# A change to a kernel

A Trainium2 kernel in raw Bass. Each change is traced through the code before it is run; then its result is given, and at the end why.

## The inputs

From the reference program:

~~~python
D_MODEL = 1024
BATCH = 1
SEQ = 512
DEPTH = 2
DEC_BATCH = 8
DEC_SEQ = 1
PAST_LEN = 4096
PAGE_SIZE = 128
N_EVEN = (DEPTH + 1) // 2
N_ODD = DEPTH // 2
POOL_WINDOWS = (2, 4, 8, 16)
POOL_GROUPS = len(POOL_WINDOWS)
POOL_WIDTH = D_MODEL // 2
POOL_GW = POOL_WIDTH // POOL_GROUPS
POOL_BUF = max(POOL_WINDOWS) - 1
MLSTM_HEADS = 4
MLSTM_WIDTH = D_MODEL // 2
MLSTM_HEAD_DIM = MLSTM_WIDTH // MLSTM_HEADS
MLSTM_CHUNK = 128
MIX_WIDTH = POOL_WIDTH + MLSTM_WIDTH
IN_AB = POOL_WIDTH + 4 * MLSTM_WIDTH + 2 * MLSTM_HEADS
S5_GROUP_WIDTH = 16
S5_GROUPS = D_MODEL // S5_GROUP_WIDTH
S5_STATE = 64
S5_CHUNK = 128
S5_DT_MIN = 1e-3
S5_DT_MAX = 1e-1
MOE_GROUPS = 4
MOE_EXPERTS_PER_GROUP = 8
MOE_EXPERTS = MOE_GROUPS * MOE_EXPERTS_PER_GROUP
MOE_TOP_K = 2
MOE_HIDDEN = 256
RMS_EPS = 1e-6
kernel_name = 'hybrid_pool_mlstm_s5_hmoe_step'
~~~

The reference program's inputs, by name, type and shape:

~~~text
x_prompt: float32 [1, 512, 1024]
x_sample: float32 [8, 1, 1024]
state_pool: float32 [1, 8, 15, 512]
state_mlstm_c: float32 [1, 8, 4, 128, 128]
state_mlstm_n: float32 [1, 8, 4, 128]
state_mlstm_m: float32 [1, 8, 4]
state_s5_re: float32 [1, 8, 64, 64]
state_s5_im: float32 [1, 8, 64, 64]
norm_mix: float32 [2, 1024]
norm_ffn: float32 [2, 1024]
norm_final: float32 [1024]
w_in_ab: float32 [1, 1024, 2568]
b_gates: float32 [1, 8]
pool_w: float32 [1, 4, 128, 128]
pool_scale: float32 [1, 512]
w_out_ab: float32 [1, 1024, 1024]
s5_lam_re: float32 [1, 64, 64]
s5_lam_im: float32 [1, 64, 64]
s5_log_step: float32 [1, 64]
s5_b_re: float32 [1, 64, 64, 16]
s5_b_im: float32 [1, 64, 64, 16]
s5_c_re: float32 [1, 64, 16, 64]
s5_c_im: float32 [1, 64, 16, 64]
s5_d: float32 [1, 1024]
w_glu: float32 [1, 1024, 2048]
moe_w_group: float32 [2, 1024, 4]
moe_b_group: float32 [2, 4]
moe_w_expert: float32 [2, 1024, 32]
moe_b_expert: float32 [2, 32]
moe_w_gate: float32 [2, 32, 1024, 256]
moe_w_up: float32 [2, 32, 1024, 256]
moe_w_down: float32 [2, 32, 256, 1024]
~~~

## The kernel

This version passes the check below. Parts that the changes do not touch are left out, as marked.

~~~python
from contextlib import ExitStack
from math import pi
import numpy as np
import concourse.bass as bass
from concourse import mybir
F32 = mybir.dt.float32
I32 = mybir.dt.int32
ALU = mybir.AluOpType
ACT = mybir.ActivationFunctionType
AX = mybir.AxisListType.X
P = 128
D = 1024
KC = D // P
SEQ = 512
NS = 8
NT = SEQ + NS
TILES = SEQ // P
ROWS = [P] * TILES + [NS]
HALF = NT // 2
WIDTHS = (2 * P, 2 * P + NS)
H = 4
GU = 64
PAIRS = GU // 2
CW = 16
# ... lines 25 to 28 left out
XSROWS = 32 + NS
E = 32
CAP = 64
ROUNDS = -(-NT // CAP)
EP = E // 2
# ... lines 34 to 51 left out
        at, n = CONST[name]
# ... lines 53 to 75 left out
X_AT = 0
CONST_AT = X_AT + 5 * D
GB_AT = CONST_AT + CONSTS + CONSTS % 2
WR_AT = GB_AT + D
SMALL_AT = WR_AT + 2 * (KC * 36 + 36)
STAGE_AT = SMALL_AT + 2216
SPARE_AT = STAGE_AT + 42920
ARENA = SPARE_AT + 4096
DMA_SCRATCH = 1024
class PsumRing:
    def __init__(self, jobs, full, freed):
        self.jobs, self.full, self.freed = jobs, full, freed
        self.at = {name: n for n, (name, _) in enumerate(jobs)}
        assert len(self.at) == len(jobs)
        seen, self.count = {}, []
        for _, eng in jobs:
# ... lines 92 to 100 left out
        eng.wait_ge(self.full, self.at[name] + 1)
    def wait_emptied(self, eng, *name):
# ... lines 103 to 108 stand in the diff
ROUTED[9:9] = [("tr", 2), ("lg", 2), ("tr", 3), ("lg", 3), ("pos", 2)]
ROUTED += [("tr", 4), ("pos", 3), ("lg", 4), ("pos", 4), ("total", 0)]
# ... lines 111 to 140 left out
def bass_hybrid_step(nc, T):
    ctx = ExitStack()
    with ctx:
        sems = {}
        def sem(name):
            if name not in sems:
                sems[name] = ctx.enter_context(nc.semaphore(name))
            return sems[name]
        arena = ctx.enter_context(nc.sbuf_tensor("arena", [P, ARENA], F32))
# ... lines 150 to 154 left out
        ps = ctx.enter_context(nc.psum_tensor("ps", [P, 8, 512], F32))
        def place(at, *shape, parts=P, base=0):
            n = int(np.prod(shape))
            assert at + n <= ARENA
            a = arena[base:base + parts, at:at + n]
            if len(shape) == 2:
                a = a.rearrange("p (a b) -> p a b", a=shape[0])
            if len(shape) == 3:
                a = a.rearrange("p (a b c) -> p a b c", a=shape[0], b=shape[1])
            if len(shape) == 4:
                a = a.rearrange("p (a b c d) -> p a b c d", a=shape[0], b=shape[1], c=shape[2])
            return a
# ... lines 167 to 175 left out
        ident, before, ones, causal = const("ident"), const("before"), const("ones"), const("causal")
        X = place(X_AT, 5, D)
        GB = place(GB_AT, D)
# ... lines 179 to 186 left out
        ss, var, root, rstd = small(5), small(5), small(5), small(5)
# ... lines 188 to 193 left out
        first, me, hit = small(E), small(E), small(2, E)
# ... lines 195 to 213 left out
        A = STAGE_AT
# ... lines 215 to 273 left out
        PICK = [place(A + at, 5, P) for at in (16768, 41760)]
        HELD = [place(A + at, 5, P) for at in (16128, 7168)]
        HELD_TMP = [place(A + at, P) for at in (16768, 7808)]
# ... lines 277 to 283 stand in the diff
        HTB = [[place(at + 1024 * b, KC, P) for b in range(2)] for at in (A + 25824, A + 16384)]
        CIN = [place(A + 20224 + 512 * n, PAIRS, CW) for n in range(2)]
        VR = [place(at, 2, L, CW) for at in (A + 21248, A + 19456)]
# ... lines 287 to 293 left out
        S5_AT = A + 21760
        BBR, BBI = place(S5_AT, PAIRS, CW), place(S5_AT + 512, PAIRS, CW)
        sp_ = [place(S5_AT + 1024 + 32 * n, PAIRS) for n in range(20)]
        PWR, PWI = place(S5_AT + 1664, PAIRS, L + 1), place(S5_AT + 1952, PAIRS, L + 1)
# ... lines 298 to 311 stand in the diff
        HR, HI = place(A, PAIRS, SC), place(A + 2304, PAIRS, SC)
# ... lines 313 to 322 left out
        H0R, H0I = place(S5_AT + 1664, PAIRS * NS), place(S5_AT + 1920, PAIRS * NS)
# ... lines 324 to 341 left out
        def tile_rows(a, i):
            return a[0:ROWS[i], i, :]
# ... lines 344 to 352 left out
        def every_fourth(x, i):
            return x.rearrange("(m i) d -> i m d", i=TILES)[i]
        def first_slots(step, g, l, k):
# ... lines 356 to 358 left out
            scale = rstd[0:n, t:t + 1].unsqueeze(1).broadcast_to((n, 2, 2))
# ... lines 360 to 363 left out
                step(g.tensor_tensor(out, hot, spread(by[:, j], CAP), ALU.mult))
# ... lines 365 to 378 stand in the diff
        for l in range(2):
# ... lines 380 to 398 left out
        def last_slot(k):
            b = (0, 2, 6, 4, 0)[k]
            return ps[:, b:b + 2, :]
        @block.sync
        def _(sp):
            def load(dst, src, name):
                sp.dma_start(dst, src).then_inc(sem(name), 16)
# ... lines 406 to 427 left out
            sp.dma_start(kv[:, :, 0:KZERO], KZ).then_inc(sem("kz_out"), 16)
            for n in range(10):
# ... lines 430 to 447 left out
                if n in (5, 7):
                    width = 2 * NT * D // P // 10
                    zeros = KZ.rearrange("p k n -> p (k n)")[:, 0:width].unsqueeze(1).broadcast_to((P, 10, width))
# ... lines 451 to 457 stand in the diff
            load(CS, T["c0"], "states_of_mlstm")
            ring.wait_emptied(sp, "z", 3)
            sp.dma_start(T["pool_p"], UE[:, :, 528 - 15:528]).then_inc(sem("pool_out"), 16)
            sp.dma_start(T["pool_us"], us).then_inc(sem("stored"), 16)
# ... lines 462 to 466 left out
            sp.dma_start(T["n_s"], n0s.rearrange("p h k -> p (h k)")).then_inc(sem("stored"), 16)
            sp.dma_start(T["m_s"], sden[:, 0:H]).then_inc(sem("stored"), 16)
# ... lines 469 to 473 left out
            load(DB, sdd.rearrange("n h -> (n h)").partition_broadcast(P), "states_of_mlstm")
            ring.wait_full(sp, "num", TILES - 1)
            for n in range(2):
# ... lines 477 to 482 stand in the diff
                sp.dma_start(EARLY_WD[c][b], T["w_down"][0][b][p]).then_inc(sem(f"early_wd_{c}"), 16)
            sp.wait_ge(sem("stored"), 16 * 4)
# ... lines 485 to 488 left out
            sp.dma_start(T["c_s"], CS).then_inc(sem("stored"), 16)
            sp.wait_ge(sem("mlstm_parts"), 1)
            sp.dma_start(T["cn_p"], CN[:, TILES - 1]).then_inc(sem("stored"), 16)
            sp.dma_start(T["m_p"], mrun[:, TILES:TILES + 1]).then_inc(sem("stored"), 16)
            def load_first(l, e, lap):
                sp.dma_start(GU0[l][lap], T["w_gu"][l][bass.ds(e, 1)].rearrange("e p k n -> p (e k) n")
                             ).then_inc(sem(f"gu0_in_{l}_{lap}"), 16)
            def load_gate_up(l, e, i, s):
                sp.dma_start(WGU[l][i][s], T["w_gu"][l][bass.ds(e, 1)].rearrange("e p k n -> p (e k) n")
                             ).then_inc(sem(f"wgu_in_{l}_{i}_{s}"), 16)
            def load_down(l, p, i, b):
                sp.dma_start(WD[l][i][b], T["w_down"][l][b][bass.ds(p, 1)].rearrange("j p k n -> p (j k) n")
                             ).then_inc(sem(f"wd_in_{l}_{i if l else b}"), 16)
            def experts(l):
                def turns(r):
                    def pair(p, i, lap, first=True):
                        n = 2 * p + E * r
                        for s in range(2):
                            if i + s:
                                sp.wait_ge(sem(f"gu_done_{l}"), n + s + 1)
                                load_gate_up(l, 2 * (p + SLOTS[l]) + s, i, s)
                            elif first:
                                sp.wait_ge(sem(f"gu_done_{l}"), n + 1)
# ... lines 512 to 515 left out
                    if not isinstance(r, int):
                        sp.wait_ge(sem(f"combined_{l}"), r + 4)
                        sp.wait_ge(sem(f"h_{2 * l + 2}"), 5)
                        if l == 0:
                            sp.wait_ge(sem("pads_ready"), 3)
# ... lines 521 to 530 left out
                    if l == 0 and isinstance(r, int):
                        sp.wait_ge(sem("gu_done_0"), 1)
                        load_first(0, 4, 0)
                        for p in (0, 1):
                            sp.wait_ge(sem("gu_done_0"), 2 * p + 2)
# ... lines 536 to 539 left out
                            sp.wait_ge(sem("gu_done_0"), 2 * p + 3)
                            load_first(0, 2 * p + 6, 1 - p)
                        sp.wait_ge(sem("gu_done_0"), 6)
# ... lines 543 to 546 left out
                        for p in (3, 4):
                            sp.wait_ge(sem("gu_done_0"), 2 * p + 1)
# ... lines 549 to 559 left out
                    else:
                        with sp.Fori(0, 2) as k:
                            for q in range(6):
# ... lines 563 to 579 stand in the diff
                    with sp.Fori(1, ROUNDS) as r:
                        with sp.If(n > r * CAP):
# ... lines 582 to 588 stand in the diff
            for b in range(2):
# ... lines 590 to 604 left out
            sp.wait_ge(sem("tables_out"), 80)
# ... lines 606 to 617 stand in the diff
            sp.wait_ge(sem("h_2"), 5)
# ... lines 619 to 629 left out
            sp.dma_start(T["s5_p"], HEND).then_inc(sem("stored"), 16)
            sp.dma_start(T["s5_sr"], SHR).then_inc(sem("stored"), 16)
            sp.dma_start(T["s5_si"], SHI).then_inc(sem("stored"), 16)
# ... lines 633 to 652 left out
            sp.wait_ge(sem("h_out"), 160)
# ... lines 654 to 664 stand in the diff
        def _(pe):
# ... lines 666 to 674 left out
            for l in range(2):
                pe.sem_inc(sem(f"xt_done_{l}"), 4)
# ... lines 677 to 931 left out
            def experts(l):
                def turns(r):
# ... lines 934 to 975 left out
                    def pair(p, half, i, lap, follows=True, turn=0, k=0, build=False):
# ... lines 977 to 1001 left out
                            mm.then_inc(sem("picks_by_pe"), 1)
# ... lines 1003 to 1007 left out
                        if build:
                            for q in range(2):
                                pe.wait_ge(sem("v_ready"), 2 * p - 12 + q + 1)
                                pe.wait_ge(sem("m_copied"), 2 * p - 12 + q + 1)
# ... lines 1012 to 1038 left out
                    else:
# ... lines 1040 to 1042 left out
                        if isinstance(r, int):
                            pe.wait_ge(sem("most_ready"), l + 1)
                            most_rows = pe.value_load(most[0:1, l:l + 1], min_val=0, max_val=NT)
# ... lines 1046 to 1077 stand in the diff
                    pe.wait_ge(sem(f"combined_{l}"), 5)
                    if l == 0:
                        pe.wait_ge(sem("m_copied"), EP + 2)
                    pe.wait_ge(sem(f"y_ready_{l}"), E + 2)
                n = turns(0)
                with pe.If(n > CAP):
# ... lines 1084 to 1087 left out
                    if l == 0:
                        pe.wait_ge(sem("pads_ready"), 4)
# ... lines 1090 to 1100 left out
            pe.wait_ge(sem("pads_ready"), 2)
# ... lines 1102 to 1117 left out
            pe.wait_ge(sem("pads_ready"), 3)
# ... lines 1119 to 1121 left out
            pe.wait_ge(sem("h_2"), 5)
# ... lines 1123 to 1230 left out
        def roots_before(n):
            return 5 * n
        def tile_squares(act, n, i, junk, k=None):
            nc.scalar.activation(junk, X[:, i, :], ACT.Square, accum_out=ss[:, i:i + 1]).then_inc(sem("squares"), 1)
            act.wait_ge(sem("squares"), 5 * n + (i if k is None else k) + 1)
        def tile_variance(dve, n, i, k):
            dve.wait_ge(sem("squares"), 5 * n + k + 1)
            nc.vector.tensor_scalar(var[:, i:i + 1], ss[:, i:i + 1], 1.0 / D, EPS, ALU.mult, ALU.add
                                    ).then_inc(sem("var_ready"), 1)
        def tile_root(act, n, i, k):
            act.wait_ge(sem("var_ready"), roots_before(n) + k + 1)
            nc.scalar.activation(root[:, i:i + 1], var[:, i:i + 1], ACT.Sqrt).then_inc(sem("root_ready"), 1)
        def tile_recip(dve, step, n, i, k):
            dve.wait_ge(sem("root_ready"), roots_before(n) + k + 1)
            step(nc.vector.reciprocal(rstd[:, i:i + 1], root[:, i:i + 1]))
        def tile_scale(dve, n, i, out):
            dve.wait_ge(sem("norm_in"), 8 * n + 16)
# ... lines 1248 to 1250 left out
        def cmul(tt, outr, outi, ar_, ai_, br_, bi_, x1, x2, sign=1):
# ... lines 1252 to 1269 left out
        def _(act):
            a = nc.scalar
            chain = [0]
            def step(ins):
                chain[0] += 1
                ins.then_inc(sem("act_steps"), 1)
                act.wait_ge(sem("act_steps"), chain[0])
# ... lines 1277 to 1299 left out
            def z_out(n, dst, func=ACT.Copy, scale=1.0):
                take(act, "z", n)
                src = slot("z", n)
                for b in range(2):
                    step(a.activation(in_time(dst, b), src[:, b, 0:2 * P].rearrange("p (i m) -> p i m", i=2), func,
                                      scale=scale))
# ... lines 1306 to 1342 left out
            for g in range(4):
                take(act, "pw", g)
                src, first = slot("pw", g), HALF // TILES
# ... lines 1346 to 1352 left out
            def make_bd(q, step):
# ... lines 1354 to 1360 left out
                ins.then_inc(sem("pads_ready"), 1)
            def clear_pad(step):
# ... lines 1363 to 1371 stand in the diff
                    act.wait_ge(sem("x_tile"), 10 * l + k + 1)
                    if k == 2 and l == 0:
                        act.wait_ge(sem("s5_by_pool"), 2)
                    if k == 3:
                        act.wait_ge(sem("h_out"), 80 * l + 32)
                    tile_squares(act, n, ORDER[k], HB[l][k % 3], k)
                def turned(k):
                    act.wait_ge(sem("routed"), routed(l, "tr", k))
                    m = ROWS[ORDER[k]]
                    a.copy(HTB[l][k % 2][:, :, 0:m],
                           role(l, ROWS_ROLE).rearrange("p b (k n) -> p (b k) n", n=P)[:, :, 0:m]
                           ).then_inc(sem("tr_copied"), 1)
# ... lines 1384 to 1390 stand in the diff
                def look_at(k):
                    squares(k)
# ... lines 1393 to 1395 left out
                if l:
                    act.wait_ge(sem("stored"), 16 * 10)
# ... lines 1398 to 1422 left out
                for b in range(2):
                    act.wait_ge(sem("first_rows"), 2 * l + b + 1)
                    a.copy(XG[l][0][:, 512 * b:512 * b + 512], main_slot(l, 0)[:, b, :]).then_inc(sem("first_copied"), 1)
            def experts(l):
                def turns(r):
# ... lines 1428 to 1430 left out
                    def pair(p, last=False):
                        n = 2 * p + E * r
                        for s in range(2):
                            act.wait_ge(sem(f"gu_done_{l}"), n + s + 1)
                            act.wait_ge(sem(f"act_ready_{l}"), n + 2)
                            a.activation(SIL[l][s], ps[:, 2 + s, 0:P], ACT.Silu).then_inc(sem(f"silu_{l}"), 1)
                        if last:
                            act.wait_ge(sem("picks_by_pe"), 6 * l + 1)
                            step(a.copy(PICK[l][:, 0:4].rearrange("p t n -> p (t n)"), ps[:, 0, :]))
                            a.copy(PICK[l][:, 4], pick_slot(4)).then_inc(sem("picks_by_act"), 1)
                            act.wait_ge(sem(f"y_out_{l}_1"), 112)
# ... lines 1442 to 1455 left out
                if l == 0:
                    act.wait_ge(sem("g_ready"), EP)
                    act.wait_ge(sem("v_ready"), EP)
                    act.wait_ge(sem("m_turned"), EP + 2)
# ... lines 1460 to 1472 stand in the diff
                            turns(r)
                    act.wait_ge(sem(f"rounds_done_{l}"), 1)
                    for t in range(5):
                        a.activation(JUNK[l], X[:, t, :], ACT.Square, accum_out=ss[:, t:t + 1]
                                     ).then_inc(sem(f"rounds_done_{l}"), 1)
                        act.wait_ge(sem(f"rounds_done_{l}"), t + 2)
                    act.wait_ge(sem(f"rounds_done_{l}"), 7)
                    a.activation(root, var, ACT.Sqrt).then_inc(sem(f"rounds_done_{l}"), 1)
                    act.wait_ge(sem(f"rounds_done_{l}"), 14)
                    if l == 0:
                        done = [14]
                        def again(ins):
                            done[0] += 1
                            ins.then_inc(sem(f"rounds_done_{l}"), 1)
                            act.wait_ge(sem(f"rounds_done_{l}"), done[0])
# ... lines 1488 to 1564 left out
        def _(dve):
            v = nc.vector
            chain = [0]
            def step(ins):
                chain[0] += 1
                ins.then_inc(sem("dve_steps"), 1)
                dve.wait_ge(sem("dve_steps"), chain[0])
            def tt(out, a, b, op):
                step(v.tensor_tensor(out, a, b, op))
# ... lines 1574 to 1580 left out
            dve.sem_inc(sem("m_copied"), 2)
# ... lines 1582 to 1661 left out
            dve.wait_ge(sem("rows_in"), 32)
# ... lines 1663 to 1665 left out
            dve.wait_ge(sem("rows_in"), 32)
# ... lines 1667 to 1695 left out
                            dve.wait_ge(sem("kz_out"), 48)
# ... lines 1697 to 1797 left out
            def recip(l, k):
# ... lines 1799 to 1805 stand in the diff
                i = ORDER[k]
                dve.wait_ge(sem("routed"), routed(0, "main", k))
                n = ROWS[i]
# ... lines 1809 to 1903 left out
            def experts(l):
                def lists_again(r):
# ... lines 1906 to 1926 left out
                    held, _ = rows_of_lists(l, ps[:, 0, 0:E], nstep)
# ... lines 1928 to 1934 left out
                def turns(r):
# ... lines 1936 to 1951 left out
                        dve.sem_inc(sem("v_ready"), 1)
                    def pair(p, k, half, follows, last=False, build=False):
# ... lines 1954 to 1983 left out
                        if build:
                            for h in range(2):
                                dve.wait_ge(sem("m_turned"), 2 * p - 12 + h + 3)
                                v.tensor_copy(M[:, bass.ds(4 * p - 24 + 2 * h, 2)].rearrange("p j r n -> p j (r n)"),
                                              turned_slot(h)).then_inc(sem("m_copied"), 1)
# ... lines 1989 to 2013 left out
                    if isinstance(r, int):
                        dve.wait_ge(sem("most_ready"), l + 1)
                        most_rows = dve.value_load(most[0:1, l:l + 1], min_val=0, max_val=NT)
                    pair(E // 2 - 2, E // 4 - 1, 0, True)
# ... lines 2018 to 2059 stand in the diff
                        dve.wait_ge(sem(f"more_in_{l}"), 160 * r)
                        dve.sem_inc(sem("marks"), 1)
                        dve.sem_inc(sem(f"combined_{l}"), 1)
                n = turns(0)
                with dve.If(n > CAP):
# ... lines 2065 to 2067 left out
                    dve.sem_inc(sem(f"rounds_done_{l}"), 1)
                    dve.wait_ge(sem(f"rounds_done_{l}"), 6)
                    v.tensor_scalar(var, ss, 1.0 / D, EPS, ALU.mult, ALU.add).then_inc(sem(f"rounds_done_{l}"), 1)
                    dve.wait_ge(sem(f"rounds_done_{l}"), 8)
# ... lines 2072 to 2082 stand in the diff
            experts(0)
            take(dve, "us")
# ... lines 2085 to 2185 left out
        def _(pool):
            g_ = nc.gpsimd
            chain = [0]
            def step(ins):
                chain[0] += 1
                ins.then_inc(sem("pool_steps"), 1)
                pool.wait_ge(sem("pool_steps"), chain[0])
# ... lines 2193 to 2196 left out
            def tt(out, a, b, op):
                step(g_.tensor_tensor(out, a, b, op))
# ... lines 2199 to 2246 left out
            for g in range(4):
# ... lines 2248 to 2255 left out
                ramp = const("ramp")[:, CW * g:CW * g + CW]
                step(g_.tensor_tensor(other[:, CW:2 * CW], src[:, CW:2 * CW], ramp, ALU.mult))
                step(g_.tensor_tensor(DT[:, g, 0:SEQ], other[:, CW:528], UE[:, g, CW:528], ALU.subtract))
# ... lines 2259 to 2265 stand in the diff
            step(g_.memset(PWI[:, :, 0], 0.0))
            for j in range(1, L + 1):
# ... lines 2268 to 2272 left out
            def experts(l):
# ... lines 2274 to 2278 left out
                pool.wait_ge(sem("kz_out"), 48)
                pool.wait_ge(sem("h_out"), 80 * l + 80)
                def matrices(q):
# ... lines 2282 to 2295 left out
                    pool.sem_inc(sem("g_ready"), 1)
                def turns(r):
                    pool.wait_ge(sem(f"lists_{l}"), 3 * r + 2)
                    pool.sem_inc(sem("marks"), 1)
                    def gather(p, half):
                        t = p + 16 * r
                        now = idx_now[:, half:half + 1]
                        pool.wait_ge(sem(f"xt_done_{l}"), 2 * t + 2)
# ... lines 2304 to 2307 left out
                        g_.indirect_dma_start(out=XG[l][half], out_offset=None, in_=hd,
# ... lines 2309 to 2321 stand in the diff
                                              ).then_inc(sem(f"y_out_{l}_{half}"), 16)
# ... lines 2323 to 2329 left out
                    pool.wait_ge(sem(f"lists_{l}"), 3 * r + 3)
# ... lines 2331 to 2337 stand in the diff
                        most_rows = pool.value_load(most[0:1, l:l + 1], min_val=0, max_val=NT)
                    if l == 0 and isinstance(r, int):
# ... lines 2340 to 2354 left out
                    else:
                        with pool.Fori(0, EP // 2 - 2) as k:
                            for p, half in ((2 * k + 1, 1), (2 * k + 2, 0)):
                                scatter(p - 1, 1 - half)
                                gather(p + 2, half)
# ... lines 2360 to 2366 stand in the diff
                            pool.wait_ge(sem(f"y_out_{l}_{s}"), 128 * r + 128 - 16 * s)
# ... lines 2368 to 2382 left out
                with pool.If(n > CAP):
                    if l == 0:
                        pool.wait_ge(sem("pads_ready"), 3)
# ... lines 2386 to 2388 left out
                    pool.wait_ge(sem(f"rounds_done_{l}"), 14)
            experts(0)
            pool.wait_ge(sem("xt_done_0"), E + 4)
# ... lines 2392 to 2405 left out
            def last_states(half):
# ... lines 2407 to 2410 left out
                for end, a_, b_, op in ((HEND[:, 0, prs], x, y, ALU.subtract), (HEND[:, 1, prs], y, x, ALU.add)):
                    tt(end, a_, tc, ALU.mult)
# ... lines 2413 to 2419 stand in the diff
                tt(SHT, y, spread(lbi, NS), ALU.mult)
                tt(o, o, SHT, op)
            pool.wait_ge(sem("h_2"), 5)
# ... lines 2423 to 2445 left out
def kernel(**inputs):
# ... lines 2447 to 2451 left out
    def rep(a):
        return np.broadcast_to(a, (P,) + a.shape)
    def groups(a):
        a = a.reshape((PAIRS, P) + a.shape[2:])
        return a.swapaxes(0, 1)
# ... lines 2457 to 2460 left out
    gu = np.concatenate([gate[..., 0:P], up[..., 0:P], gate[..., P:], up[..., P:]], axis=-1)
    gu = gu.reshape(2, E, KC, P, 512).transpose(0, 1, 3, 2, 4)
    down = n["moe_w_down"].reshape(2, EP, 4, P, 2, 512).transpose(0, 4, 1, 3, 2, 5)
# ... lines 2464 to 2471 stand in the diff
        w_router=np.stack([kmajor(np.concatenate([n["moe_w_group"][l], n["moe_w_expert"][l]], -1)) for l in range(2)]),
        b_router=np.stack([rep(np.concatenate([n["moe_b_group"][l], n["moe_b_expert"][l]])) for l in range(2)]),
        pool_w=n["pool_w"][0].transpose(1, 0, 2), pool_rows=n["state_pool"][0].reshape(120, 512),
# ... lines 2475 to 2481 left out
        s5_h0r=groups(n["state_s5_re"][0].transpose(1, 2, 0)).reshape(P, -1),
        s5_h0i=groups(n["state_s5_im"][0].transpose(1, 2, 0)).reshape(P, -1),
# ... lines 2484 to 2487 left out
    T, feed = {}, {}
    for k, a in arrays.items():
        feed[f"in_{k}"] = a = np.ascontiguousarray(a)
        T[k] = nc.dram_tensor(f"in_{k}", a.shape, mybir.dt.from_np(a.dtype), kind="ExternalInput").ap()
    for k, s in _OUT.items():
        T[k] = nc.dram_tensor(f"out_{k}", s, F32, kind="ExternalOutput").ap()
    for k, s in _SHAPES.items():
        T[k] = nc.dram_tensor(f"scratch_{k}", s, F32, kind="Internal").ap()
# ... lines 2496 to 2509 left out
~~~

## The check

Each version is built for the chip and then run in the instruction-level simulator with its race detector on. The run must end, and the outputs must be finite and agree with the reference within bounds. A version can fail by a data race, a semaphore race, a deadlock, NaN or inf, wrong values, a read of memory that it has not written, or a refusal by the build. The simulator fills memory that was never written with NaN and refuses most reads of bytes that still belong to an earlier tile.

## Change 1, to the kernel above

~~~diff
--- before.py
+++ after.py
@@ -103,6 +103,7 @@
         n = self.at[name]
         eng.wait_ge(self.freed[self.jobs[n][1]], self.count[n])
 ORDER = (0, 1, 2, TILES, TILES - 1)
+BY_POOL = (1, TILES)
 ROUTED = [("main", 0), ("main", 1), ("main", 2), ("main", 3), ("main", 4)]
 ROUTED[1:1] = [("tr", 0), ("lg", 0)]
 ROUTED[4:4] = [("tr", 1), ("lg", 1), ("pos", 0)]
@@ -277,7 +278,8 @@
         HELD_BY = [place(A + at, 2, 2) for at in (16896, 7936)]
         YE = [[place(A + 17408 + D * b, D) for b in range(2)], [GB, place(A + 7168, D)]]
         YL = [place(A + at, 2, 512) for at in (18432, 7168)]
-        YG = [[[place(A + at, D) for at in (D * t, late)] for t, late in enumerate((5120, 6144, 7168, 17408, 14336))],
+        YG = [[[place(at, D) for at in (first, A + late)] for first, late in
+               zip([SPARE_AT + D * t for t in range(TILES)] + [A + 4096], (5120, 6144, 7168, 17408, 14336))],
               [[place(A + at + D * j, D) for j in range(2)] for at in (12288, 14336, 28832, 30880)]]
         YG[1].append([place(A + at, D) for at in (20480, 22528)])
         HB = [[place(A + at, D) for at in (27904, 28928, 24736)], [place(A + 22592, D), place(A + 23616, D), GB]]
@@ -298,14 +300,15 @@
         GTMP = place(S5_AT + 2240, 2, L + 1, CW)
         VTMP = place(A + 42144, 2, L, CW)
         BACKR, BACKI = place(S5_AT + 1024 + 320, PAIRS, L), place(S5_AT + 2528, PAIRS, L)
-        DSK = place(S5_AT + 2952, KC)
+        DSK, DNORM = place(S5_AT + 2952, KC), place(S5_AT + 2960, KC)
         BIN = [place(A + 24736 + 512 * n, PAIRS, CW) for n in range(2)]
         BTMP = [place(A + 30016 + 512 * n, PAIRS, CW) for n in range(2)]
+        BNORM = BTMP[1]
         M = place(A + 24736, PAIRS, 2, P)
         GR, GI = place(A + 32928, PAIRS, L + 1, CW), place(A + 37536, PAIRS, L + 1, CW)
         HC = place(A + 32928, 5, D)
         HX = place(A, GU, TILES, CW)
-        HS = place(A + 4096, D)
+        GF = place(A + 8192, D)
         JUNK = [place(A + 5120, D), place(A + 38048, D)]
         PAD = place(A + 12288, GU, 2 * CW, parts=XSROWS)
         U = place(A + 5120, GU, UC)
@@ -365,14 +368,11 @@
             return g.tensor_tensor(HELD[l][0:n, k], HELD[l][0:n, k], HELD_TMP[l][0:n], ALU.add)
         def by_group(a):
             return a.rearrange("p (g c) -> p g c", c=CW)
-        def norm_of_experts(l, t):
-            if l:
-                return X[:, t, :], HC[:, t, :], GB
-            if t == TILES:
-                return X[:, t, :], HS, GB
-            return by_group(X[:, t, :]), HX[:, :, t, :], by_group(GB)
-        def combined_order(l):
-            return range(5) if l else ORDER
+        COMBINED = (0, TILES, 1, 2, TILES - 1)
+        def tile_added(l, t):
+            return 48 * l + 64 if t in BY_POOL else 32 * l + 48
+        def tile_landed(l, t):
+            return 48 * l + 48 if t in BY_POOL else 32 * l + 48
         def pick_slot(t):
             return ps[:, t // 4, P * (t % 4):P * (t % 4) + P]
         ROLES = []
@@ -451,7 +451,6 @@
                     sp.dma_start(yd[(n - 5) // 2].rearrange("t c -> (t c)").rearrange("(p a b) -> p a b", p=P, a=10),
                                  zeros).then_inc(sem("kz_out"), 16)
             sp.wait_ge(sem("h_0"), 5)
-            load(GB, T["norms"][2], "norm_in")
             sp.dma_start(T["pool_s"], T["pool_buf"]).then_inc(sem("stored"), 16)
             sp.wait_ge(sem("w_in_exp"), H + 1)
             sp.wait_ge(sem("pool_mixed"), H)
@@ -477,6 +476,8 @@
                 load(BIN[n], T["s5_cb"][2 + n], "s5_in")
             load(place(S5_AT + 1024, 5 * PAIRS), T["params"], "s5_in")
             load(DSK, T["s5_d"], "s5_in")
+            load(BNORM, T["s5_norm"], "s5_in")
+            load(DNORM, T["s5_norm_d"], "s5_in")
             def early_gate_up(e, c):
                 sp.dma_start(EARLY_GU[c], T["w_gu"][0][e]).then_inc(sem(f"early_gu_{c}"), 16)
             def early_down(p, c, b):
@@ -563,17 +564,22 @@
                                 pair(6 * k + q, q % 3, q // 3)
                         pair(12, 0, 0, first=False)
                 turns(0)
-                if l == 0:
-                    sp.wait_ge(sem(f"gu_done_{l}"), E)
-                    sp.wait_ge(sem(f"xt_done_{l}"), E + 4)
+                if l:
+                    load(GF, T["norms"][1], "norm_in")
+                else:
+                    sp.wait_ge(sem("kz_out"), 48)
+                    sp.wait_ge(sem("v_ready"), EP)
+                    sp.wait_ge(sem("g_ready"), EP)
+                    load(H0R, T["s5_h0r"], "s5_in")
+                    load(H0I, T["s5_h0i"], "s5_in")
+                    sp.wait_ge(sem("gu_done_0"), E)
+                    sp.wait_ge(sem("xt_done_0"), E + 4)
                 sp.wait_ge(sem(f"y_out_{l}_1"), 112)
                 sp.wait_ge(sem(f"y_out_{l}_0"), 128)
-                for k, t in enumerate(combined_order(l)):
+                for t in (TILES, *range(TILES)):
                     for j in range(2):
                         at = NT * j + P * t
                         load(YG[l][t][j][0:ROWS[t]], yd[l][at:at + ROWS[t]], f"tile_in_{t}")
-                    if l and k == 0:
-                        load(GB, T["norms"][4], "norm_in")
                 sp.wait_ge(sem("most_ready"), l + 1)
                 n = sp.value_load(most[0:1, l:l + 1], min_val=0, max_val=NT)
                 with sp.If(n > CAP):
@@ -582,7 +588,7 @@
                             turns(r)
                     if l:
                         sp.wait_ge(sem(f"rounds_done_{l}"), 1)
-                        load(GB, T["norms"][4], "norm_in")
+                        load(GF, T["norms"][1], "norm_in")
                     sp.wait_ge(sem(f"rounds_done_{l}"), 14)
             sp.wait_ge(sem("s5_by_pool"), 2)
             sp.wait_ge(sem("stored"), 16 * 7)
@@ -606,12 +612,8 @@
             sp.wait_ge(sem("down_done_0"), E)
             def load_turns(half):
                 load(TURNS[half], T["turns"].rearrange("p (h n) -> h p n", h=2)[half], "turns_in")
+            sp.wait_ge(sem(f"tile_in_{TILES - 1}"), tile_landed(0, TILES - 1))
             load_turns(0)
-            sp.wait_ge(sem("kz_out"), 48)
-            sp.wait_ge(sem("v_ready"), EP)
-            sp.wait_ge(sem("g_ready"), EP)
-            load(H0R, T["s5_h0r"], "s5_in")
-            load(H0I, T["s5_h0i"], "s5_in")
             sp.wait_ge(sem("s5_parts"), 2)
             sp.dma_start(kv[:, :, KZERO:KROW // 2], KS.rearrange("p n l w -> p n (l w)")).then_inc(sem("taps_out"), 16)
             sp.wait_ge(sem("taps_out"), 16)
@@ -654,11 +656,12 @@
             for b in range(2):
                 load_down(1, 1, 1, b)
             experts(1)
-            for i in range(TILES):
-                sp.wait_ge(sem("h_4"), i + 1)
-                sp.dma_start(every_fourth(T["y"][0:SEQ], i), HC[:, i, :]).then_inc(sem("stored"), 16)
-            sp.wait_ge(sem("h_4"), 5)
-            sp.dma_start(T["y"][SEQ:NT, :], tile_rows(HC, TILES)).then_inc(sem("stored"), 16)
+            for k, i in enumerate(COMBINED):
+                sp.wait_ge(sem("h_4"), k + 1)
+                if i < TILES:
+                    sp.dma_start(every_fourth(T["y"][0:SEQ], i), HC[:, i, :]).then_inc(sem("stored"), 16)
+                else:
+                    sp.dma_start(T["y"][SEQ:NT, :], tile_rows(HC, TILES)).then_inc(sem("stored"), 16)
             sp.wait_ge(sem("pool_out"), 16)
             sp.wait_ge(sem("stored"), 16 * (1 + 1 + 1 + 2 + 2 + 3 + 5))
         @block.tensor
@@ -1046,32 +1049,35 @@
                         for p in range(12, EP):
                             pair(p, p % 2, p % 3, p // 3, follows=p < EP - 1, turn=p // 3 % 2, k=p // 6)
                     if isinstance(r, int):
-                        order = combined_order(l)
                         def stored(k):
-                            t = order[k]
-                            pe.wait_ge(sem(f"tile_in_{t}"), 32 * l + 48)
+                            t = COMBINED[k]
+                            pe.wait_ge(sem(f"tile_in_{t}"), tile_landed(l, t))
                             m = ROWS[t]
                             for b in range(2):
-                                pe.matmul(last_slot(k)[0:m, b, :], ident[0:m, 0:m],
-                                          YG[l][t][1][0:m, 512 * b:512 * b + 512], start=True, stop=False)
-                        def picked(k):
-                            t = order[k]
+                                mm = pe.matmul(last_slot(k)[0:m, b, :], ident[0:m, 0:m],
+                                               YG[l][t][1][0:m, 512 * b:512 * b + 512], start=False, stop=True)
+                            mm.then_inc(sem("picks_by_pe"), 1)
+                        def picked(k, alone):
+                            t = COMBINED[k]
                             m = ROWS[t]
                             for b in range(2):
-                                mm = pe.matmul(last_slot(k)[0:m, b, :], PICK[l][:, t, 0:m], YL[l][:, b], start=False, stop=True)
-                            mm.then_inc(sem("picks_by_pe"), 1)
+                                mm = pe.matmul(last_slot(k)[0:m, b, :], PICK[l][:, t, 0:m], YL[l][:, b], start=True, stop=alone)
+                            if alone:
+                                mm.then_inc(sem("picks_by_pe"), 1)
                         pe.wait_ge(sem("picks_by_act"), 2 * l + 1)
-                        stored(0)
                         pe.wait_ge(sem(f"y_ready_{l}"), E + 2)
                         pe.wait_ge(sem("picks_by_act"), 2 * l + 2)
-                        picked(0)
-                        for k in range(1, 5):
-                            if k == 1 and l == 0:
-                                pe.wait_ge(sem("m_copied"), EP + 2)
-                            if k == 4:
-                                pe.wait_ge(sem(f"combined_{l}"), 1)
-                            stored(k)
-                            picked(k)
+                        picked(0, True)
+                        if l == 0:
+                            pe.wait_ge(sem("m_copied"), EP + 2)
+                        picked(1, True)
+                        picked(2, False)
+                        picked(3, False)
+                        stored(2)
+                        stored(3)
+                        pe.wait_ge(sem(f"combined_{l}"), 1)
+                        picked(4, False)
+                        stored(4)
                         return most_rows
                     pe.wait_ge(sem(f"y_ready_{l}"), E * r + E + 2)
                 def drained():
@@ -1363,9 +1369,10 @@
                 step(a.copy(PAD.rearrange("p g c -> p (g c)"),
                             before[0:XSROWS, 0:1].broadcast_to((XSROWS, 2 * D))))
             def fill_pad(step):
-                rows_ = by_group(HS[0:NS])
-                step(a.copy(PAD[0:NS, :, CW:2 * CW], rows_))
-                a.copy(PAD[XSROWS - NS:XSROWS, :, 0:CW], rows_).then_inc(sem("pads_ready"), 1)
+                rows_ = by_group(X[0:NS, TILES])
+                r = rstd[0:NS, TILES:TILES + 1]
+                step(a.activation(PAD[0:NS, :, CW:2 * CW], rows_, ACT.Copy, scale=r))
+                a.activation(PAD[XSROWS - NS:XSROWS, :, 0:CW], rows_, ACT.Copy, scale=r).then_inc(sem("pads_ready"), 1)
             def router(l, gate):
                 n = 2 * l + 1
                 def squares(k):
@@ -1384,7 +1391,7 @@
                 def normal(k):
                     i = ORDER[k]
                     buf = HB[l][k % 3]
-                    act.wait_ge(sem("root_read"), 5 * l + k + 1)
+                    act.wait_ge(sem("root_read"), 10 * l + k + 1)
                     a.activation(buf, X[:, i], ACT.Copy, scale=rstd[:, i:i + 1]).then_inc(sem("normal_rows"), 1)
                     act.wait_ge(sem("normal_rows"), 5 * l + k + 1)
                     act.dma_start(hd[i * P:i * P + ROWS[i], :], buf[0:ROWS[i]]).then_inc(sem("h_out"), 16)
@@ -1460,13 +1467,32 @@
                     for q in range(2):
                         make_bd(q, step)
                     clear_pad(step)
-                for k, t in enumerate(combined_order(l)):
+                def squares(k):
                     act.wait_ge(sem(f"combined_{l}"), k + 1)
-                    tile_squares(act, 2 * l + 2, t, JUNK[l], k)
-                    tile_root(act, 2 * l + 2, t, k)
+                    tile_squares(act, 2 * l + 2, COMBINED[k], JUNK[l], k)
+                def roots(k):
+                    tile_root(act, 2 * l + 2, COMBINED[k], k)
+                squares(0)
+                squares(1)
+                roots(0)
                 if l == 0:
-                    act.wait_ge(sem("h_2"), 4)
+                    act.wait_ge(sem("root_read"), 5 + 1)
+                    a.activation(HX[:, :, 0, :], by_group(X[:, 0, :]), ACT.Copy, scale=rstd[:, 0:1]).then_inc(sem("h_2"), 1)
+                squares(2)
+                roots(1)
+                if l == 0:
+                    act.wait_ge(sem("root_read"), 5 + 2)
                     fill_pad(step)
+                roots(2)
+                squares(3)
+                roots(3)
+                squares(4)
+                roots(4)
+                if l == 0:
+                    act.wait_ge(sem("root_read"), 5 + 5)
+                    i = TILES - 1
+                    a.activation(HX[:, 0:GU // 2, i, :], by_group(X[:, i, :])[:, 0:GU // 2], ACT.Copy,
+                                 scale=rstd[:, i:i + 1]).then_inc(sem("h_2"), 1)
                 with act.If(n > CAP):
                     with act.Fori(1, ROUNDS) as r:
                         with act.If(n > r * CAP):
@@ -1799,7 +1825,7 @@
                 i = ORDER[k]
                 dve.wait_ge(sem("root_ready"), roots_before(2 * l + 1) + k + 1)
                 v.reciprocal(rstd[:, i:i + 1], root[:, i:i + 1]).then_inc(sem("root_read"), 1)
-                dve.wait_ge(sem("root_read"), 5 * l + k + 1)
+                dve.wait_ge(sem("root_read"), 10 * l + k + 1)
             def variance(l, k):
                 tile_variance(dve, 2 * l + 1, ORDER[k], k)
             def mixed(k):
@@ -2018,42 +2044,63 @@
                     pair(E // 2 - 1, E // 4 - 1, 1, False, isinstance(r, int))
                     if isinstance(r, int):
                         nn_ = 2 * l + 2
-                        order = combined_order(l)
-                        def add_stored(k):
-                            t = order[k]
+                        def add_stored(t, j):
+                            dve.wait_ge(sem(f"tile_in_{t}"), tile_landed(l, t))
+                            step(v.tensor_tensor(X[:, t, :], X[:, t, :], YG[l][t][j], ALU.add))
+                        def add_last(k):
+                            t = COMBINED[k]
                             m = ROWS[t]
-                            dve.wait_ge(sem(f"tile_in_{t}"), 32 * l + 48)
-                            step(v.tensor_tensor(X[0:m, t, :], X[0:m, t, :], YG[l][t][0][0:m], ALU.add))
-                        def add_last(k):
-                            t = order[k]
-                            m = ROWS[t]
+                            dve.wait_ge(sem(f"tile_in_{t}"), tile_added(l, t))
                             dve.wait_ge(sem("picks_by_pe"), 6 * l + k + 2)
                             v.tensor_tensor(X[0:m, t, :], X[0:m, t, :],
                                             last_slot(k).rearrange("p b n -> p (b n)")[0:m], ALU.add
                                             ).then_inc(sem(f"combined_{l}"), 1)
                         def variance(k):
-                            tile_variance(dve, nn_, order[k], k)
-                        def scale(k):
-                            t = order[k]
-                            tile_recip(dve, step, nn_, t, k)
-                            dve.wait_ge(sem(f"combined_{l}"), k + 1)
-                            x, out, g = norm_of_experts(l, t)
-                            v.scalar_tensor_tensor(out, x, rstd[:, t:t + 1], g, ALU.mult,
-                                                   ALU.mult).then_inc(sem(f"h_{nn_}"), 1)
-                        for k in range(3):
-                            add_stored(k)
+                            tile_variance(dve, nn_, COMBINED[k], k)
+                        def recip(k):
+                            t = COMBINED[k]
+                            if l:
+                                tile_recip(dve, step, nn_, t, k)
+                            else:
+                                dve.wait_ge(sem("root_ready"), roots_before(nn_) + k + 1)
+                                v.reciprocal(rstd[:, t:t + 1], root[:, t:t + 1]).then_inc(sem("root_read"), 1)
+                        def scale(k, at=0):
+                            t = COMBINED[k]
+                            if l:
+                                dve.wait_ge(sem(f"combined_{l}"), k + 1)
+                                v.scalar_tensor_tensor(HC[:, t, :], X[:, t, :], rstd[:, t:t + 1], GF, ALU.mult,
+                                                       ALU.mult).then_inc(sem("h_4"), 1)
+                            else:
+                                dve.wait_ge(sem("root_read"), 5 + k + 1)
+                                v.tensor_scalar(HX[:, at:GU, t, :], by_group(X[:, t, :])[:, at:GU], rstd[:, t:t + 1], None,
+                                                ALU.mult).then_inc(sem("h_2"), 1)
+                        add_stored(0, 0)
+                        add_stored(0, 1)
                         add_last(0)
-                        add_stored(3)
                         add_last(1)
                         variance(0)
-                        add_stored(4)
-                        dve.wait_ge(sem("norm_in"), 8 * nn_ + 16)
-                        for k in range(5):
-                            if k < 3:
-                                add_last(k + 2)
-                            if k < 4:
-                                variance(k + 1)
-                            scale(k)
+                        add_last(2)
+                        variance(1)
+                        recip(0)
+                        if l:
+                            dve.wait_ge(sem("norm_in"), 32)
+                            scale(0)
+                        recip(1)
+                        if l:
+                            scale(1)
+                        add_stored(2, 0)
+                        variance(2)
+                        add_last(3)
+                        recip(2)
+                        scale(2)
+                        add_stored(TILES - 1, 0)
+                        variance(3)
+                        add_last(4)
+                        recip(3)
+                        scale(3)
+                        variance(4)
+                        recip(4)
+                        scale(4, GU // 2)
                         dve.wait_ge(sem(f"h_{nn_}"), 5)
                         return most_rows
                     else:
@@ -2072,11 +2119,16 @@
                     v.reciprocal(rstd, root).then_inc(sem(f"rounds_done_{l}"), 1)
                     dve.wait_ge(sem(f"rounds_done_{l}"), 9)
                     if l:
-                        dve.wait_ge(sem("norm_in"), 64)
+                        dve.wait_ge(sem("norm_in"), 48)
                     for t in range(5):
-                        x, out, g = norm_of_experts(l, t)
-                        v.scalar_tensor_tensor(out, x, rstd[:, t:t + 1], g, ALU.mult, ALU.mult
-                                               ).then_inc(sem(f"rounds_done_{l}"), 1)
+                        if l:
+                            ins = v.scalar_tensor_tensor(HC[:, t, :], X[:, t, :], rstd[:, t:t + 1], GF, ALU.mult, ALU.mult)
+                            ins.then_inc(sem(f"rounds_done_{l}"), 1)
+                        elif t < TILES:
+                            ins = v.tensor_scalar(HX[:, :, t, :], by_group(X[:, t, :]), rstd[:, t:t + 1], None, ALU.mult)
+                            ins.then_inc(sem(f"rounds_done_{l}"), 1)
+                        else:
+                            dve.sem_inc(sem(f"rounds_done_{l}"), 1)
                     dve.wait_ge(sem(f"rounds_done_{l}"), 14)
                 dve.sem_inc(sem("x_tile"), 5)
             router(0, mixed)
@@ -2259,7 +2311,10 @@
                 if g == 0:
                     pool.wait_ge(sem("early_parts"), 2)
                 pool.sem_inc(sem("pool_mixed"), 1)
-            pool.wait_ge(sem("s5_in"), 64)
+            pool.wait_ge(sem("s5_in"), 96)
+            for n in range(2):
+                tt(BIN[n], BIN[n], BNORM, ALU.mult)
+            tt(DSK, DSK, DNORM, ALU.mult)
             cmul(tt, BBR, BBI, spread(qr_, CW), spread(qi_, CW), BIN[0], BIN[1], BTMP[0], BTMP[1])
             pool.sem_inc(sem("s5_by_pool"), 1)
             step(g_.memset(PWR[:, :, 0], 1.0))
@@ -2309,13 +2364,18 @@
                                               in_offset=bass.IndirectOffsetOnAxis(ap=now, axis=0),
                                               bounds_check=NT - 1, oob_is_err=False
                                               ).then_inc(sem(f"xg_in_{l}_{half}"), 16)
-                    def scatter(p, half):
+                    def scatter(p, half, ahead=False):
                         now = idx_now[:, 2 + half:3 + half]
-                        pool.wait_ge(sem(f"y_ready_{l}"), 2 * p + E * r + 4)
+                        if ahead:
+                            pool.wait_ge(sem(f"y_out_{l}_{half}"), 112)
+                        else:
+                            pool.wait_ge(sem(f"y_ready_{l}"), 2 * p + E * r + 4)
                         pool.sem_inc(sem("marks"), 1)
                         g_.tensor_copy(now, idx_dest[:, bass.ds(p, 1)]).then_inc(sem(f"idx_dest_{l}"), 1)
                         pool.wait_ge(sem(f"idx_dest_{l}"), p + EP * r + (1 if isinstance(r, int) else 0))
                         pool.sem_inc(sem("marks"), 1)
+                        if ahead:
+                            pool.wait_ge(sem(f"y_ready_{l}"), 2 * p + 4)
                         g_.indirect_dma_start(out=yd[l], out_offset=bass.IndirectOffsetOnAxis(ap=now, axis=0),
                                               in_=YE[l][half], in_offset=None,
                                               bounds_check=2 * NT - 1, oob_is_err=False
@@ -2331,7 +2391,7 @@
                     pool.sem_inc(sem("marks"), 1)
                     if l == 0 and isinstance(r, int):
                         pool.wait_ge(sem("stored"), 16 * 7)
-                        pool.wait_ge(sem("s5_in"), 96)
+                        pool.wait_ge(sem("s5_in"), 128)
                         step(g_.tensor_scalar(CIN[1], CIN[1], -1.0, None, ALU.mult))
                     if isinstance(r, int):
                         pool.wait_ge(sem("most_ready"), l + 1)
@@ -2360,7 +2420,15 @@
                         scatter(EP - 4, 0)
                         gather(EP - 1, 1)
                     scatter(EP - 3, 1)
-                    scatter(EP - 2, 0)
+                    scatter(EP - 2, 0, isinstance(r, int))
+                    if isinstance(r, int):
+                        def rows_in(t, j):
+                            m = ROWS[t]
+                            pool.wait_ge(sem(f"tile_in_{t}"), tile_landed(l, t))
+                            return g_.tensor_tensor(X[0:m, t, :], X[0:m, t, :], YG[l][t][j][0:m], ALU.add)
+                        step(rows_in(TILES, 0))
+                        rows_in(TILES, 1).then_inc(sem(f"tile_in_{TILES}"), 16)
+                        rows_in(1, 0).then_inc(sem("tile_in_1"), 16)
                     if not isinstance(r, int):
                         scatter(EP - 1, 1)
                         for s in range(2):
@@ -2413,7 +2481,7 @@
                     tt(part, b_, ts_, ALU.mult)
                     tt(end, end, part, op)
                 pool.sem_inc(sem("ends_ready"), 1)
-            pool.wait_ge(sem("s5_in"), 128)
+            pool.wait_ge(sem("s5_in"), 160)
             for o, x, y, op in ((SHR, H0R, H0I, ALU.subtract), (SHI, H0I, H0R, ALU.add)):
                 x, y = (z.rearrange("p (r n) -> p r n", n=NS) for z in (x, y))
                 tt(o, x, spread(lbr, NS), ALU.mult)
@@ -2464,8 +2532,9 @@
     glu = n["w_glu"][0]
     arrays = dict(
         const=constants(), x_prompt=n["x_prompt"][0], x_sample=n["x_sample"][:, 0],
-        norms=np.stack([rep(a) for a in (n["norm_mix"][0], n["norm_ffn"][0], n["norm_mix"][1], n["norm_ffn"][1],
-                                         n["norm_final"])]),
+        norms=np.stack([rep(a) for a in (n["norm_mix"][0], n["norm_final"])]),
+        s5_norm=groups(np.broadcast_to(n["norm_mix"][1].reshape(GU, 1, CW), (GU, 64, CW))),
+        s5_norm_d=n["norm_mix"][1].reshape(KC, P).T,
         w_gate8=kmajor(w[:, 2560:2568]), b_gates=n["b_gates"][0].reshape(2, H).T, m0=n["state_mlstm_m"][0],
         pool_scale=n["pool_scale"][0].reshape(H, P).T,
         norm_ffn=n["norm_ffn"].reshape(2, KC, P).transpose(2, 0, 1),
~~~

### Trace

1. Hunks in order:
- `BY_POOL` names tiles 1 and 4.
- `YG[0][t][0]` moves to SPARE for t 0..3 and stays at A+4096 for t=4.
- `DNORM`, `BNORM=BTMP[1]` and `GF` at A+8192 are added; `HS` goes.
- `COMBINED=(0,4,1,2,3)`, `tile_added` and `tile_landed` are added.
- SP: the `GB` load of norms[2] goes; two more `s5_in` loads; `GF` loads; H0R/H0I move into experts(0); a `tile_in_3` wait precedes `load_turns(0)`; y stores follow COMBINED.
- PE: picked first, stored second; tiles 0 and 4 picked alone.
- ACT: `fill_pad` reads X; half of the HX work moves to ACT; `root_read` uses 10l.
- DVE: new combine order and new fallback scale.
- Pool: norm multiplies, `s5_in` thresholds +32, `scatter(ahead)`, `rows_in`.
- Host: norms has two rows; `s5_norm` and `s5_norm_d` are added.

2. Space. SPARE_AT+1024·t for t=0..3 ends at SPARE_AT+4096 = ARENA, so `assert at + n <= ARENA` holds exactly. The zip has 4+1 firsts and 5 lates. DNORM is A+24720..24728, below BIN at A+24736. GF is A+8192..9216, clear of YL[1] (7168..8192) and YG[1] (from 12288). HX is A..A+4096, now disjoint from every YG[0]. JUNK[0] equals YG[0][0][1] at A+5120: ACT writes it after `combined_0` ≥ 1, and `step` has completed `add_stored(0, 1)` before that. The overlap is ordered.

3. `tile_in` counts. The old 48 means 16 earlier plus two YG loads. Layer 0: tiles 0,2,3 reach 48; tiles 1,4 land at 48 and the Pool adds 16, giving 64. Layer 1: tiles 0,2,3 reach 80; tiles 1,4 land at 64+32=96 and finish at 112. `tile_landed(1)` is 96 or 80, `tile_added(1)` 112 or 80. All agree. The layer 0 Pool increment precedes layer 1 loads through `combined_0` and `h_2`.

4. Is every contribution added exactly once? Tile 0: DVE adds j=0 and j=1, PE gives the pick. Tile 4: Pool adds both, the first under `step`, so the second sees it. Tile 1: Pool adds j=0, PE adds j=1. Tiles 2,3: DVE adds j=0, PE j=1. Each is complete. Pool's X writes follow `h_out` 80l+80, which follows ACT's normal-row reads of X, and DVE's `add_last` waits `tile_added`. Only GpSimd and SBUF are involved, as GpSimd's lack of PSUM access requires.

5. Pool increments of 16 on an arithmetic instruction: the Trainium skill's overview gives 1 for compute semaphores. The printed code has `pe.sem_inc(..., 4)` and `dve.sem_inc(..., 5)`, but those are sequencer increments. No printed builder check refuses 16; this remains a small residue.

6. PSUM. Slots by k: banks 0-1, 2-3, 6-7, 4-5, 0-1. `picked(0)` opens with start=True after `picks_by_act` 2l+2; `picked(1)` waits `m_copied` EP+2 for l=0. Banks 6-7 and 4-5 each get pick start=True, then stored start=False. By the Trainium skill's PSUM page, the first clears bits in that bank and quadrants and sets its columns, so the second adds. No other group opens in between. `picked(4)` waits `combined_l` ≥ 1, the read of banks 0-1. `picks_by_pe` after 6l+1 goes 6l+2,3,4,5,6 for k=0..4, exactly `6 * l + k + 2`.

7. Deadlock between ACT and DVE, layer 0. DVE: add_last 0,1, variance 0, add_last 2, variance 1, recip 0 and 1. ACT: squares 0,1, roots 0, wait `root_read` 6, squares 2 (needs combined 3, already issued), roots 1. Recip 1 then gives 7, and ACT fills the pad. DVE variance 2 needs squares 2; recip 2 needs roots 2, after the pad; squares 3 needs `combined` 4 from add_last(3), placed before recip 2. Variance 3, then add_last(4), recip 3; squares 4 needs combined 5. Recip 4 gives `root_read` 10, releasing ACT's last half. No cycle. In layer 1 the HX waits vanish; the sequence still runs.

8. `h_2` count: ACT tile 0, DVE tiles 1, 2, 3 upper half, ACT tile 3 lower half = 5. `h_4`: DVE scales k=0..4 = 5, and SP pairs k+1 with COMBINED. Router waits: root_read 0..5, experts(0) 6..10, router 1 from 11, hence `10 * l + k + 1`.

9. Same-engine reads: the layer 0 `scale` drops the `combined` wait. The variance wait on `squares` 10+k+1 came from ACT after its `combined` k+1 wait, so X is complete. `root_read` covers the rstd scalar. ACT's `fill_pad` waits `root_read` 7, i.e. tile 4's reciprocal at k=1. Its input is [8, 64, 16], matching PAD's slices. `scale=r` has 8 partitions; `PAD[32:40]` starts on a quadrant, as before.

10. `scatter(14, 0, ahead)`: half 0 scatters p=0..12 even are seven, 112, so the `idx_now` bytes are free. `idx_dest` reaches 15 = p+1; then `y_ready` 2p+4 = 32 guards YE. SP's 128 and 112 counts then follow, before `rows_in` can pass. No circular wait: YG loads need those scatters, and none of their other waits depends on `rows_in`.

11. `norm_in`: 16, then GF 32; scale waits 32, fallback waits 48 after the reload. Does GF overwrite live weights? In SP, `pair(12, 0, 0, first=False)` has already waited `gu_done` 26, but the WGU and GU0 addresses are left out. A+8192..12288 is one 4096-word gate-up slot in size; the lines cannot decide further. SPARE's other users and TURNS' address are also unseen.

12. `s5_in`: four loads plus two = 96; CIN 128; H0 160. H0 loads come after `g_ready` EP, which follows Pool's 128 wait, so they cannot satisfy it. H0R covers PWR; the moved waits (`kz_out`, `v_ready`, `g_ready`) travelled with the loads. What no longer precedes them is `tables_out` 80, `s5_parts` not having preceded them before. The source of the tables is left out, so this is open.

13. Values. Norm folded into B: `groups` of [64,64,16] gives [128,32,16], equal to BIN. BNORM is read before `cmul` uses BTMP[1], all under `tt` steps. DSK takes channel-major norm as [128,8]. State terms need no norm. BNORM's earlier tenant is unseen.

14. Fallback: rounds_done 9 plus four HX scales plus a `sem_inc` = 14. The early `sem_inc` cannot make 14 before all four complete. ACT's repeated `fill_pad` reads rstd from step 9.

15. Weighing: every count, order and bank that can be formed closes. The riskiest new accesses are the GF and SPARE destinations and the earlier H0 loads; printed guards are `gu_done` 26, `gu_done_0` E with `xt_done_0` E+4, and `g_ready`/`v_ready` EP. No fault follows from the printed lines, so the forecast is a pass.

Verdict before the run: it passes the check (chance of passing: 72 in 100).

### Result

The version passed the check. It also gave the right result on a Trainium2 chip.

## Why change 1 passed

A near version failed with a data race:

~~~text
RaceCondition: Single-core race (core 0)
WRITE(arena) without proper synchronization with prior op WRITE(arena) that updates tile_in_2 to 32, but this WRITE only waited on tile_in_2 >= 16. The prior op is SDMA packets on HWDGE queue of SP (qSPDynamicHW) engines 0,1,2,3,4,5,6,7,8,9,10,11,12,13,14,15 (#138 on engine 0).
Prior Instruction I-301 :  SP DMACopy out=[dt.float32@arena_set+11992:[[56960, 128], [1, 1024]]] in=[dt.float32@scratch_yd0_set+262144:[[1024, 128], [1, 1024]]] queue=qSPDynamicHW mode=Copy oob_is_err=True cce_op=AluOpType.bypass single_packet=False ant_dge_precooked=True  update:S[tile_in_2]+=16
[cut]
~~~

From that version to this one:

~~~diff
--- before.py
+++ after.py
@@ -279,5 +279,6 @@
         YE = [[place(A + 17408 + D * b, D) for b in range(2)], [GB, place(A + 7168, D)]]
         YL = [place(A + at, 2, 512) for at in (18432, 7168)]
-        YG = [[[place(A + at, D) for at in (D * t, late)] for t, late in enumerate((5120, 6144, 7168, 17408, 14336))],
+        YG = [[[place(at, D) for at in (first, A + late)] for first, late in
+               zip([SPARE_AT + D * t for t in range(TILES)] + [A + 4096], (5120, 6144, 7168, 17408, 14336))],
               [[place(A + at + D * j, D) for j in range(2)] for at in (12288, 14336, 28832, 30880)]]
         YG[1].append([place(A + at, D) for at in (20480, 22528)])
~~~

The easiest place to break is the first layer-0 `HX` write. `HX = place(A, GU, TILES, CW)` spans A to A+4096, and one tile's slice is strided over all of it. ACT writes tile 0's slice after `root_read` 6, and DVE may not yet have waited for tile 2's load.

In the near version `YG[0][2][0]` was at A+2048. Message and code agree: `ARENA` is the row length 56960, so A = 56960 − 4096 − 42920 = 9944, and A+2048 = 11992, I-301's destination. Its source offset 262144 is 256·1024, tile 2, j=0. It raises `tile_in_2` to 32, while the racing write had waited only for 16. The second instruction is cut; likely it is ACT's `HX[:, :, 0, :]` activation.

The starting kernel had the same addresses, but DVE made all five `add_stored` calls, each with `tile_in` at 48, before its first `scale`. The change lets tile 0 be normalised earlier, so that order is gone.

The zip puts tiles 0 to 3 in SPARE and tile 4 at A+4096, right after `HX`. The deciding rule comes from the code and message: overlapping bytes need synchronization with the DMA's completion, as a wait on its semaphore gives. Here, with float32 buffers, disjoint bytes remove the need.

The trace in hindsight. The forecast was right. Step 2 decided it with "HX is A..A+4096, now disjoint from every YG[0]", but it did not say which wait had gone, and step 15 ranked other accesses as riskiest.

Step 1 is false in "half of the HX work moves to ACT": ACT writes tile 0 and half of tile 3, one and a half tiles of four. Step 8 is false in "root_read 0..5": the first router waits for 1 to 5. Step 12 is false in "What no longer precedes them is tables_out 80": SP's own waits on `down_done_0` at E, `gu_done_0` at E, `xt_done_0` at E + 4, both `y_out_0` counts and `most_ready` at 1 now also come after the H0 loads.

Steps 11, 12 and 13 rested on left-out addresses or waits. The pass settles for this run the 16-count increment of step 5, and the `GF`, SPARE, `BNORM` and H0 destinations on the path taken. Whether the `n > CAP` fallback ran is not shown.

To carry over. When a change lets one tile's output be written before all tiles' DMA inputs are awaited, compare that output's full strided span with every input buffer still being loaded. Each overlap needs that load known to be complete, as by a wait on its semaphore, or a separate address.
